# A change to a kernel

A Trainium2 kernel in raw Bass. Each change is traced through the code before it is run; then its result is given, and at the end why.

## The inputs

From the reference program:

~~~python
D_MODEL = 1024
BATCH = 1
SEQ = 256
DEPTH = 2
CHUNK = 64
Q_BLOCK = 128
HEAD_DIM = 64
EPS = 1e-6
ROPE_THETA = 500000.0
ROPE_DIMS = HEAD_DIM // 4
A_HEADS = 4
A_VDIM = 2 * HEAD_DIM
B_HEADS = 8
B_LEFT_CHUNKS = 8
B_BAND = (B_LEFT_CHUNKS + 1) * CHUNK
REL_CLIP = 128
C_HEADS = 8
BRANCH_WIDTH = 512
N_BRANCH = 3
PEER_HEADS = 8
N_KEYS = 128
N_EXPERTS = N_KEYS * N_KEYS
PEER_QDIM = 256
PEER_HALF = PEER_QDIM // 2
PEER_TOPK = 16
PEER_TOKEN_BLOCK = 128
A_QK_W = A_HEADS * 2 * HEAD_DIM
A_V_W = A_HEADS * A_VDIM
B_W = B_HEADS * HEAD_DIM
C_W = C_HEADS * HEAD_DIM
GATE_W = N_BRANCH * D_MODEL
SPLIT_SIZES = (A_QK_W, A_QK_W, A_V_W, B_W, B_W, B_W, C_W, C_W, C_W, GATE_W)
SPLIT_POINTS = tuple(int(v) for v in np.cumsum(SPLIT_SIZES)[:-1])
IN_COLS = sum(SPLIT_SIZES)
kernel_name = 'hybrid_diff_band_stickbreak_peer'
_drawn_inputs = setup_inputs
def setup_inputs(seed: int = 0) -> dict:
    key = jax.random.key(seed)
    ks = jax.random.split(key, 20)
    nrm = lambda k, shape, sc: jax.random.normal(k, shape, jnp.float32) * sc
    gain = lambda k, shape: 1.0 + 0.02 * jax.random.normal(k, shape, jnp.float32)
    return {
        'x': nrm(ks[0], (BATCH, SEQ, D_MODEL), 1.0),
        'norm1_g': gain(ks[1], (DEPTH, D_MODEL)),
        'w_in': nrm(ks[2], (DEPTH, D_MODEL, IN_COLS), D_MODEL ** -0.5),
        'a_qnorm_g': gain(ks[3], (DEPTH, HEAD_DIM)),
        'a_knorm_g': gain(ks[4], (DEPTH, HEAD_DIM)),
        'lam_q1': nrm(ks[5], (DEPTH, HEAD_DIM), 0.1),
        'lam_k1': nrm(ks[6], (DEPTH, HEAD_DIM), 0.1),
        'lam_q2': nrm(ks[7], (DEPTH, HEAD_DIM), 0.1),
        'lam_k2': nrm(ks[8], (DEPTH, HEAD_DIM), 0.1),
        'a_subln_g': gain(ks[9], (DEPTH, A_VDIM)),
        'b_qnorm_g': gain(ks[10], (DEPTH, HEAD_DIM)),
        'b_knorm_g': gain(ks[11], (DEPTH, HEAD_DIM)),
        'b_rel_bias': nrm(ks[12], (DEPTH, B_HEADS, 2 * REL_CLIP + 1), 0.1),
        'w_branch': nrm(ks[13], (DEPTH, N_BRANCH, BRANCH_WIDTH, D_MODEL), BRANCH_WIDTH ** -0.5),
        'w_out': nrm(ks[14], (DEPTH, D_MODEL, D_MODEL), D_MODEL ** -0.5),
        'norm2_g': gain(ks[15], (DEPTH, D_MODEL)),
        'peer_wq': nrm(ks[16], (DEPTH, D_MODEL, PEER_HEADS * PEER_QDIM), D_MODEL ** -0.5),
        'peer_subkeys': nrm(ks[17], (DEPTH, 2, PEER_HEADS, N_KEYS, PEER_HALF), PEER_HALF ** -0.5),
        'peer_u': nrm(ks[18], (DEPTH, N_EXPERTS, D_MODEL), D_MODEL ** -0.5),
        'peer_v': nrm(ks[19], (DEPTH, N_EXPERTS, D_MODEL), PEER_HEADS ** -0.5),
    }
def setup_inputs(seed=0):
    import zlib
    import numpy as np
    out = dict(_drawn_inputs(seed))
    spreads = {}
    factors = {'b_qnorm_g': 4.161, 'b_knorm_g': 4.197}
    for name, (base, spread) in spreads.items():
        noise = np.random.default_rng([zlib.crc32(name.encode()), seed]).standard_normal(out[name].shape)
        drawn = base * np.exp(spread * noise) if base else spread * noise
        out[name] = __import__('jax').numpy.asarray(drawn.astype(out[name].dtype))
    for name, factor in factors.items():
        out[name] = (out[name] * factor).astype(out[name].dtype)
    return out
~~~

## The kernel

This version passes the check below. Parts that the changes do not touch are left out, as marked.

~~~python
import math
from contextlib import ExitStack
import numpy as np
import concourse.bass as bass
from concourse import mybir
D, T, LAYERS = 1024, 256, 2
P = 128
TT = T // P
KC = D // P
HD = 64
A_HEADS, B_HEADS, C_HEADS = 4, 8, 8
PEER_HEADS, KEYS, TOPK = 8, 128, 16
REL = 128
SLOTS, SLOT = 4, 1024
N_QKV, N_GATE, N_BR, N_OUT, N_WQ = 36, 24, 12, 8, 16
# ... lines 16 to 34 stand in the diff
C_N1, C_N2, C_SUB, C_LAMI, C_OML, C_COS, C_SIN = 0, 8, 16, 17, 18, 19, 35
C_GAIN, C_LAM = 51, 307
N_PAR = 563
# ... lines 38 to 43 left out
class Signal:
    def __init__(self, sem, per_layer, start=0):
        self.sem, self.per_layer, self.start = sem, per_layer, start
    def at(self, layer, n):
        return layer * self.per_layer + (self.start + n)
# ... lines 49 to 51 left out
    def one(self, ins):
        self.n += 1
def build(nc, x_in, stream, w_u, w_v, subk, params, bias_in, out):
    F = mybir.dt.float32
    FR = mybir.dt.float32r
    U32 = mybir.dt.uint32
    BF = mybir.dt.bfloat16
# ... lines 59 to 62 left out
    with ctx:
        def sb(name, shape, dt=F):
            return ctx.enter_context(nc.sbuf_tensor(name, shape, dt))
        def sem(name):
            return ctx.enter_context(nc.semaphore(name))
        def overlay(*tensors):
            with ExitStack() as region:
                return [region.enter_context(nc.sbuf_tensor(n, shape, dt)) for n, shape, dt in tensors]
        ident = sb("ident", [P, P])
# ... lines 72 to 78 stand in the diff
        qk_rs = sb("qk_rs", [P, 8, 8])
        ya_ss = sb("ya_ss", [P, 2, 4])
        ya_rs = sb("ya_rs", [P, 2, 4])
# ... lines 82 to 105 stand in the diff
        arena = sb("arena", [P, KEYS * T])
        ps = ctx.enter_context(nc.psum_tensor("ps", [P, 8, 512], F))
        def view(off, *shape):
# ... lines 109 to 148 left out
        G = view(0, KEYS, T)
        htmp = view(TOK, 4, 512)
        par = view(PAR, N_PAR)
        strict, below, ones = (view(MASKS + P * k, P) for k in range(3))
        rope_t = view(ROPE, 2, 8, 16)
        lam_w = view(LAMW, 2, HD)
# ... lines 155 to 171 stand in the diff
        x_parked = Signal(sem("x_parked"), 1)
        par_loaded = Signal(sem("par_loaded"), 16)
        bias_loaded = Signal(sem("bias_loaded"), 16)
        subk_loaded = Signal(sem("subk_loaded"), 16)
        constants = sem("constants")
        layer_done = Signal(sem("layer_done"), 2, 2)
# ... lines 178 to 225 left out
        s_ready = Signal(sem("s_ready"), 8)
        best_ready = Signal(sem("best_ready"), 2)
        best_exp = Signal(sem("best_exp"), 2)
# ... lines 229 to 237 stand in the diff
        v_mm = Signal(sem("v_mm"), PAIRS, 2)
        dve_chain, act_chain, pool_chain = sem("dve_chain"), sem("act_chain"), sem("pool_chain")
        dve_loop = sem("dve_loop")
        seen_sp, seen_dve, seen_pool, seen_pe = sem("seen_sp"), sem("seen_dve"), sem("seen_pool"), sem("seen_pe")
# ... lines 242 to 262 left out
            n -= N_OUT
            return (pq_mm, n // 2 + 1) if n % 2 else (w_used, 45 + n // 2 + 1)
        SCORE_BANK = (2, 6)
# ... lines 266 to 271 stand in the diff
            par_, g = (c - 2) % 2, (c - 2) // 2
            return 0, par_, [par_ + 4 * g, par_ + 4 * g + 2]
        block = ctx.enter_context(nc.Block())
        @block.sync
        def _(sp):
            sp.dma_start(x[:], x_in).then_inc(x_loaded, 16)
            def load(layer, n, slot, source, signal=w_ready):
                sp.wait_ge(signal.sem, signal.at(layer, n))
                sp.sem_inc(seen_sp, 1)
                sp.dma_start(raw[:, slot, :], source).then_inc(w_loaded[slot].sem, 16)
            with sp.Fori(0, LAYERS) as layer:
# ... lines 283 to 287 left out
                def load_u(j, n, slot, signal=w_ready):
                    load(layer, n, slot, w_u[bass.ds(layer * KEYS + j, 1), :, :].rearrange("a p n -> p (a n)"), signal)
                def load_v(j, n, slot):
                    load(layer, n, slot, w_v[bass.ds(layer, 1), :, bass.ds(j, 1), :].rearrange(
                        "a p b n -> p (a b n)"))
                for i in range(SLOTS):
                    load_u(KEYS - N_EARLY + i, N_STREAM + i + 1 - SLOTS, i)
# ... lines 295 to 314 stand in the diff
                    for i in range(SLOTS):
                        load_v(r * SLOTS + (2 * LATE + i), r * SLOTS + (N_V + i + 1 - SLOTS), i)
            sp.wait_ge(layer_done.sem, layer_done.at(LAYERS, 0))
            sp.dma_start(out, x[:]).then_inc(stored, 16)
            sp.wait_ge(stored, 16)
        @block.gpsimd
        def _(pool):
            own = Count()
            def fill(t, value):
                own.one(nc.gpsimd.memset(t, value).then_inc(pool_chain, 1))
# ... lines 325 to 327 left out
            pool.wait_ge(pool_chain, own.n)
            own.one(nc.gpsimd.affine_select(out=ident[:], in_=ident[:], compare_op=ALU.not_equal, fill=1.0,
                                              base=0, pattern=[[-1, P]], channel_multiplier=1).then_inc(pool_chain, 1))
            own.one(nc.gpsimd.memset(blockmask[0:64, P + 64:2 * P], NEG).then_inc(pool_chain, 1))
            own.one(nc.gpsimd.iota(iota[:], pattern=[[1, P]], base=0, channel_multiplier=0,
                                     allow_small_or_imprecise_dtypes=True).then_inc(pool_chain, 1))
            pool.wait_ge(pool_chain, own.n)
            pool.sem_inc(constants, 1)
# ... lines 336 to 343 stand in the diff
                def inverse_root(dst, src, count, wait_for, n, ready):
                    pool.wait_ge(wait_for.sem, wait_for.at(layer, n))
                    pool.sem_inc(seen_pool, 1)
                    own.one(nc.gpsimd.tensor_scalar(dst, src, 1.0 / count, EPS, ALU.mult, ALU.add).then_inc(pool_chain, 1))
                    pool.wait_ge(pool_chain, own.n)
# ... lines 349 to 352 left out
                for mask in (ones, strict, below):
                    own.one(nc.gpsimd.memset(mask, 1.0).then_inc(pool_chain, 1))
                pool.wait_ge(pool_chain, own.n)
                own.one(nc.gpsimd.affine_select(out=strict, in_=strict, compare_op=ALU.is_gt, fill=0.0, base=0,
                                                pattern=[[1, P]], channel_multiplier=-1).then_inc(pool_chain, 1))
# ... lines 358 to 360 left out
                pool.sem_inc(seen_pool, 1)
                nc.gpsimd.tensor_tensor(bias[:], bias[:],
                                        blockmask[:].unsqueeze(1).broadcast_to([P, B_HEADS, 2 * P]),
                                        ALU.add).then_inc(bias_ready.sem, 1)
                def mask_keeps():
                    for i in range(2):
                        pool.wait_ge(logs_summed.sem, logs_summed.at(layer, i + 1))
                        pool.sem_inc(seen_pool, 1)
                        if i == 0:
                            pool.wait_ge(masks_ready.sem, masks_ready.at(layer, 1))
                            pool.sem_inc(seen_pool, 1)
# ... lines 372 to 381 left out
                    inverse_root(qk_rs[:, i, :], qk_ss[:, i, :], HD, ss_ready, i + 1, qkrs_ready)
                mask_keeps()
                for t in range(TT):
# ... lines 385 to 420 stand in the diff
        @block.tensor
        def _(pe):
            mm = nc.tensor.matmul
            for s in (h_mm, v_mm, g_mm):
                pe.sem_inc(s.sem, s.start)
            def product(out_, left, right, start, stop, group=False):
                mm(out_, left[0], right[0], start=start, stop=False, skip_group_check=group)
                mm(out_, left[0], right[1], start=False, stop=False, skip_group_check=group)
                return mm(out_, left[1], right[0], start=False, stop=stop, skip_group_check=group)
# ... lines 430 to 434 left out
            with pe.Fori(0, LAYERS) as layer:
# ... lines 436 to 531 left out
                def prob_transposes(i):
                    t, _ = by_head(i)
# ... lines 534 to 621 left out
                with pe.Fori(0, EARLY // 2) as r:
                    for k in range(2):
                        pe.wait_ge(early_gelu.sem, early_gelu.at(layer, r * 2 + (k - 1)))
                        for e in range(2):
                            pe.wait_ge(early_ready.sem, early_ready.at(layer, r * SLOTS + (2 * k + e + 1)))
                            for kc in range(KC):
                                last = product(ps[:, 2 + k, e * T:(e + 1) * T],
                                               [w[:, 2 * k + e, kc * P:(kc + 1) * P] for w in (w_hi, w_lo)],
# ... lines 630 to 666 stand in the diff
                        pe.wait_ge(w_ready.sem, w_ready.at(layer, n + (e + 1)))
                        for kc in range(KC):
                            last = product(ps[:, k, e * T:(e + 1) * T],
                                           [w[:, slot + e, kc * P:(kc + 1) * P] for w in (w_hi, w_lo)],
                                           [h[:, kc, :] for h in (hT_hi, hT_lo)], start=(kc == 0), stop=(kc == KC - 1))
                    last.then_inc(h_mm.sem, 1)
                def expert_out(p, k, slot, n, final=False):
                    pe.wait_ge(wgt_ready.sem, wgt_ready.at(layer, p + 1))
                    for e in range(2):
                        pe.wait_ge(w_ready.sem, w_ready.at(layer, n + (e + 1)))
                        for t in range(TT):
                            for half in range(2):
                                last = product(ps[:, 4 + 2 * t + half, :],
                                               [w[:, k, e * T + t * P:e * T + (t + 1) * P] for w in (wgt_hi, wgt_lo)],
                                               [w[:, slot + e, half * 512:(half + 1) * 512] for w in (w_hi, w_lo)],
# ... lines 682 to 691 stand in the diff
                    u_and_v(it * 2 + 2, 0)
                expert_out(LATE - 1, 1, 2, N_V - 2)
                with pe.Fori(0, KEPT // 2 - 1) as it:
                    for k in range(2):
                        expert_out(it * 2 + (LATE + k), k, 2 * k, it * SLOTS + (N_V + 2 * k))
                expert_out(PAIRS - 2, 0, 0, N_DVE - 4)
                expert_out(PAIRS - 1, 1, 2, N_DVE - 2, final=True)
        @block.scalar
# ... lines 700 to 706 stand in the diff
            with act.Fori(0, LAYERS) as layer:
                def load_small():
                    act.wait_ge(wgt_ready.sem, wgt_ready.at(layer, 0))
                    act.dma_start(par[:], params[bass.ds(layer, 1), :, :].rearrange("a p n -> p (a n)")
# ... lines 711 to 714 left out
                def split(n):
                    if n < SLOTS:
                        act.wait_ge(v_mm.sem, v_mm.at(layer, n // 2 - 1))
                    else:
                        sig, count = used(n - SLOTS)
                        act.wait_ge(sig.sem, sig.at(layer, count))
                    w = w_loaded[n % SLOTS]
                    act.wait_ge(w.sem, w.at(layer, 16 * (n // SLOTS + 1)))
                    f(w_hi[:, n % SLOTS, :], raw[:, n % SLOTS, :], ACT.Copy).then_inc(hi_ready.sem, 1)
# ... lines 724 to 803 left out
                def take_probT(i):
                    t, _ = by_head(i)
# ... lines 806 to 814 left out
                for i in range(16):
                    t, _ = by_head(i)
# ... lines 817 to 846 left out
                def split_e(slot, rnd, sig, count):
                    act.wait_ge(sig.sem, sig.at(layer, count))
                    act.wait_ge(w_loaded[slot].sem, w_loaded[slot].at(layer, rnd * 16 + 16))
                    f(w_hi[:, slot, :], raw[:, slot, :], ACT.Copy).then_inc(hi_ready.sem, 1)
                for n in range(N_WQ // 2):
# ... lines 852 to 858 left out
                    f(pqT[:, 2 * n:2 * n + 2, :], ps[:, 4 + n % 4, :].rearrange("p (a b) -> p a b", a=2),
                      ACT.Copy).then_inc(pq_ready.sem, 1)
                for n in range(8):
                    act.wait_ge(s_mm.sem, s_mm.at(layer, n + 1))
                    f(scores[:, n // 4, (n % 4) * 4:(n % 4) * 4 + 4, :],
                      ps[:, n, :].rearrange("p (a b) -> p a b", a=4), ACT.Copy).then_inc(s_ready.sem, 1)
                def early_pair(q, k, rnd, first=False):
                    for e in range(2):
                        sig, count = used(N_STREAM - 2 + e) if first else (early_mm, q)
                        split_e(2 * (1 - k) + e, rnd, sig, count)
                    act.wait_ge(early_mm.sem, early_mm.at(layer, q + 1))
                    at = KEYS - N_EARLY
                    f(G[:, at:at + 2, :] if first else G[:, bass.ds(q * 2 + at, 2), :],
                      ps[:, 2 + k, :].rearrange("p (a b) -> p a b", a=2), ACT.Gelu).then_inc(early_gelu.sem, 1)
# ... lines 873 to 879 left out
                early_pair(0, 0, N_STREAM // SLOTS, first=True)
                early_pairs(1, 10)
# ... lines 882 to 923 stand in the diff
                        experts(it * 2 + (k + 1), 1 - k)
                for e in range(2):
                    split_e(2 + e, FIRST + LATE - 1, h_mm, LATE)
                act.wait_ge(h_mm.sem, h_mm.at(layer, LATE))
                f(act_h[:, 1, :], ps[:, 1, :], ACT.Gelu).then_inc(gelu_ready.sem, 1)
                with act.Fori(0, KEPT // 2) as it:
                    for k in range(2):
                        for e in range(2):
                            split_e(2 * k + e, it + (FIRST + LATE), v_mm, it * 2 + (LATE - 1 + k))
                act.wait_ge(act_chain, own.n)
                act.sem_clear(act_chain)
                own.n = 0
        @block.vector
# ... lines 937 to 943 stand in the diff
            with dve.Fori(0, LAYERS) as layer:
                def split(n):
                    for i in n:
                        dve.wait_ge(hi_ready.sem, hi_ready.at(layer, i + 1))
                        v.tensor_tensor(w_lo[:, i % SLOTS, :], raw[:, i % SLOTS, :],
                                        w_hi[:, i % SLOTS, :].bitcast(F), ALU.subtract).then_inc(w_ready.sem, 1)
                def norm(which):
                    if which == 0:
                        split((2, 3))
                    for n in range(4):
# ... lines 954 to 956 left out
                        v.tensor_tensor(htmp[:, n, :].rearrange("p (a b) -> p a b", a=4),
                                        ps[:, n, :].rearrange("p (a b) -> p a b", a=4),
                                        gain.unsqueeze(2).broadcast_to([P, 4, P]), ALU.mult).then_inc(gained.sem, 1)
                    for n in range(4):
# ... lines 961 to 964 left out
                        v.tensor_tensor(lo, htmp[:, n, :].rearrange("p (a b) -> p a b", a=4), hi.bitcast(F),
                                        ALU.subtract).then_inc(hT_ready.sem, 1)
# ... lines 967 to 986 left out
                def head_norm(i):
# ... lines 988 to 995 left out
                    if ten < 2:
                        own.one(last.then_inc(dve_chain, 1))
                        dve.wait_ge(dve_chain, own.n)
                        pair = tok[:, ten, t, :].rearrange("p (h d) -> p h d", h=8)[:, :, 0:16].rearrange(
# ... lines 1000 to 1027 left out
                for i in range(2):
                    part = slice(3 * i, 3 * i + 3)
# ... lines 1030 to 1053 left out
                def score_max(i):
# ... lines 1055 to 1060 left out
                    add = (blockmask[:, off:off + n].unsqueeze(1).broadcast_to([P, 2, n]) if i < 8
# ... lines 1062 to 1066 left out
                def probabilities(i):
                    t, _ = by_head(i)
# ... lines 1069 to 1118 left out
                for u in range(12):
# ... lines 1120 to 1125 left out
                    part = merged[:, d0:d0 + 2, :]
# ... lines 1127 to 1153 left out
                def top(values, best, where_):
# ... lines 1155 to 1184 left out
                def places(t):
# ... lines 1186 to 1199 left out
                    for s, e in ((0, eq), (1, eq2)):
                        own.one(v.tensor_tensor(e[:], e[:], keys[:, :, s, :].unsqueeze(2).broadcast_to([P, 8, 16, 16]),
                                                  ALU.mult).then_inc(dve_chain, 1))
                    dve.wait_ge(dve_chain, own.n)
                    for s, e in ((0, eq), (1, eq2)):
                        own.one(v.tensor_reduce(rt_tok[:, t, s, :].rearrange("p (h k) -> p h k", h=8), e[:], AX.X,
                                                  ALU.add).then_inc(dve_chain, 1))
                def weights(t):
# ... lines 1208 to 1210 left out
                    own.one(v.tensor_reduce(gsum[:], bd[:, t, :].rearrange("p (h k) -> p h k", h=8), AX.X, ALU.add).then_inc(dve_chain, 1))
# ... lines 1212 to 1220 left out
                choose(1)
                weights(0)
                places(1)
# ... lines 1224 to 1261 stand in the diff
                    v.tensor_tensor(a, a, G[:, at, :], ALU.mult).then_inc(dve_loop, 1)
                    dve.wait_ge(dve_loop, 1)
                    dve.sem_inc(seen_dve, 1)
                    dve.wait_ge(v_mm.sem, v_mm.at(layer, p - 1))
                    v.tensor_copy(wgt_hi[:, k, :], act_h[:, k, :]).then_inc(dve_loop, 1)
                    dve.wait_ge(dve_loop, 2)
                    dve.sem_clear(dve_loop)
                    v.tensor_tensor(wgt_lo[:, k, :], act_h[:, k, :], wgt_hi[:, k, :].bitcast(F), ALU.subtract
# ... lines 1270 to 1285 stand in the diff
                        experts(it * 2 + (k + 1), 1 - k, bass.ds(it * 4 + 2 * (k + 1), 2))
# ... lines 1287 to 1293 stand in the diff
                        at = bass.ds(it * 4 + (2 * LATE + 2 * k), 2)
                        dve.wait_ge(v_mm.sem, v_mm.at(layer, it * 2 + (LATE + k - 1)))
                        v.tensor_copy(wgt_hi[:, k, :].rearrange("p (a b) -> p a b", a=2), G[:, at, :]
                                      ).then_inc(dve_loop, 1)
                        dve.wait_ge(dve_loop, 1)
                        dve.sem_clear(dve_loop)
                        v.tensor_tensor(wgt_lo[:, k, :].rearrange("p (a b) -> p a b", a=2), G[:, at, :],
                                        wgt_hi[:, k, :].bitcast(F).rearrange("p (a b) -> p a b", a=2), ALU.subtract
                                        ).then_inc(wgt_ready.sem, 1)
# ... lines 1303 to 1305 left out
                for t in range(TT):
                    v.tensor_copy(x[:, t, :].rearrange("p (a b) -> p a b", a=2), ps[:, 4 + 2 * t:6 + 2 * t, :]
                                  ).then_inc(layer_done.sem, 1)
                dve.wait_ge(dve_chain, own.n)
                dve.sem_clear(dve_chain)
# ... lines 1311 to 1365 left out
~~~

## The check

Each version is built for the chip and then run in the instruction-level simulator with its race detector on. The run must end, and the outputs must be finite and agree with the reference within bounds. A version can fail by a data race, a semaphore race, a deadlock, NaN or inf, wrong values, a read of memory that it has not written, or a refusal by the build. The simulator fills memory that was never written with NaN and refuses most reads of bytes that still belong to an earlier tile. The race detector takes semaphore waits and drains, with what follows from them, as order. Queue order serves between TensorE's matmuls and transposes, except in the row-tile case below; on another engine it does not order a compute instruction's write after an earlier compute instruction's read, whatever the distance. It also counts as data races, when nothing orders them, two engines on one PSUM bank and 32-partition quadrant, reads included; two matmuls from different row tiles of one tiling mode into one bank and quadrant; and two Pool instructions in which different Q7 cores both read or both write the same 16 partitions, the cores being counted from each operand's start partition. A wait on an engine's compute instruction covers its earlier compute instructions. Most reads of SBUF or PSUM bytes last written under another tensor's name are refused, padding included.

## Change 1, to the kernel above

~~~diff
--- before.py
+++ after.py
@@ -16,19 +16,20 @@
 N_STREAM = N_QKV + N_GATE + N_BR + N_OUT + N_WQ
 PAIRS = KEYS // 2
 EARLY = 18
-FILL = 8
+FILL = 32
 KEPT = FILL + EARLY
 LATE = PAIRS - KEPT
 N_EARLY = 2 * EARLY
 N_LAYER = N_STREAM + 4 * PAIRS
-N_HI = N_LAYER - 2 * FILL
-N_DVE = N_HI - N_EARLY
-N_V = N_STREAM + 4 * LATE
+N_POOL = N_EARLY + 2
+N_DVE = N_LAYER - N_POOL
+N_FILL = N_STREAM - 2
+N_LATE = N_FILL + 2 * FILL
+N_V = N_LATE + 4 * LATE
+GROUPS = T // 4
 ROUNDS = N_LAYER // SLOTS
 N_USED = 27 + 12 + 6 + 8
 UP_ORDER = (2, 1, 0)
-GROUP = 4
-FILL_AT, FILL_TAKEN = (3, 7), 7
 EPS = 1e-6
 SCALE = HD ** -0.5
 NEG = -1e30
@@ -72,7 +73,6 @@
         iota = sb("iota", [P, P])
         blockmask = sb("blockmask", [P, 2 * P])
         half_neg = sb("half_neg", [P, 8])
-        keys_b, = overlay(("keys_b", [P, 2, T], BF))
         ssq = sb("ssq", [P, 2])
         rstd = sb("rstd", [P, 2])
         qk_ss = sb("qk_ss", [P, 8, 8])
@@ -82,24 +82,15 @@
         lam = sb("lam", [P, 8])
         gsum = sb("gsum", [P, 8])
         ginv = sb("ginv", [P, 8])
-        sb("rest_of_keys_b", [P, 72])
         raw = sb("raw", [P, SLOTS, SLOT])
-        _, *hot = overlay(("at_w_hi", [P, SLOTS // 2, SLOT], F), ("hot_0", [P, 2, KEYS, GROUP], BF),
-                          ("hot_1", [P, 2, KEYS, GROUP], BF))
-        hT_full, = overlay(("hT_full", [P, KC, T], F))
         w_hi = sb("w_hi", [P, SLOTS, SLOT], FR)
-        _, hot_w_1, weight_parts = overlay(("at_w_lo", [P, SLOTS // 2, SLOT], F),
-                                           ("hot_w_1", [P, 3, KEYS, GROUP], BF), ("weight_parts", [P, 3, T], BF))
-        fill_h, = overlay(("fill_h", [P, 2, 512], F))
         w_lo = sb("w_lo", [P, SLOTS, SLOT], FR)
         hT_hi = sb("hT_hi", [P, KC, T], FR)
         hT_lo = sb("hT_lo", [P, KC, T], FR)
-        g_part_b = sb("g_part_b", [P, 2 * KEPT, 4])
-        hot_w_0, key_of = overlay(("hot_w_0", [P, 3, KEYS, GROUP], BF), ("key_of", [P, KEYS, GROUP], BF))
-        hot_w = (hot_w_0, hot_w_1)
+        hot = overlay(("hot_0", [P, 2, 4, KEYS], F), ("hot_1", [P, 2, 4, KEYS], F))
         wgt_hi, wgt_lo = overlay(("wgt_hi", [P, 2, 512], FR), ("wgt_lo", [P, 2, 512], FR))
         x = sb("x", [P, TT, D])
-        route, g_part_a = overlay(("route", [P, 3, T], F), ("g_part_a", [P, 2 * KEPT, 4], F))
+        route, = overlay(("route", [P, 3, T], F))
         act_h = sb("act_h", [P, 2, 512])
         _, m_hi, m_lo = overlay(("at_tok", [P, TOK + 8], F), ("m_hi", [P, KC, T], FR), ("m_lo", [P, KC, T], FR))
         _, y_hi, y_lo = overlay(("at_qkt", [P, QKT], F), ("y_hi", [P, 3, 4, T], FR), ("y_lo", [P, 3, 4, T], FR))
@@ -155,17 +146,15 @@
         nmax, rsum, rinv = (view(MRG + 384 + 32 * k, 16, 2) for k in range(3))
         x_loaded = sem("x_loaded")
         w_loaded = [Signal(sem(f"w_loaded{s}"), ROUNDS * 16) for s in range(SLOTS)]
-        hi_ready = Signal(sem("hi_ready"), N_HI, SLOTS)
+        hi_ready = Signal(sem("hi_ready"), N_LAYER, SLOTS)
         w_ready = Signal(sem("w_ready"), N_DVE, SLOTS)
-        early_ready = Signal(sem("early_ready"), N_EARLY)
+        early_ready = Signal(sem("early_ready"), N_POOL)
         early_mm = Signal(sem("early_mm"), EARLY)
         early_gelu = Signal(sem("early_gelu"), EARLY, 2)
-        full_ready = Signal(sem("full_ready"), 1)
-        fill_mm = Signal(sem("fill_mm"), FILL)
-        fill_gelu = Signal(sem("fill_gelu"), FILL, 2)
+        fill_mm = Signal(sem("fill_mm"), 2 * FILL)
+        fill_gelu = Signal(sem("fill_gelu"), FILL)
         fill_used = Signal(sem("fill_used"), FILL, 2)
-        part_ready = Signal(sem("part_ready"), 64)
-        part_used = Signal(sem("part_used"), 64, 2)
+        kept_done = Signal(sem("kept_done"), GROUPS, 4)
         w_used = Signal(sem("w_used"), N_USED)
         masks_ready = Signal(sem("masks_ready"), 1)
         y_split = Signal(sem("y_split"), 3)
@@ -229,9 +218,10 @@
         rt_ready = Signal(sem("rt_ready"), 2)
         rtT_mm = Signal(sem("rtT_mm"), 2)
         route_ready = Signal(sem("route_ready"), 2)
-        hot_ready = Signal(sem("hot_ready"), 64)
-        g_mm = Signal(sem("g_mm"), 64, 4)
-        g_ready = Signal(sem("g_ready"), 64, 4)
+        hot_ready = Signal(sem("hot_ready"), GROUPS)
+        hot_weighted = Signal(sem("hot_weighted"), GROUPS)
+        g_mm = Signal(sem("g_mm"), GROUPS, 4)
+        g_ready = Signal(sem("g_ready"), GROUPS, 4)
         h_mm = Signal(sem("h_mm"), LATE, 2)
         gelu_ready = Signal(sem("gelu_ready"), LATE, 2)
         wgt_ready = Signal(sem("wgt_ready"), PAIRS, 2)
@@ -266,6 +256,8 @@
         GATE_STEPS = (0, 1, 2, 3, 7, 8, 11, 12)
         def by_head(i):
             return (i % 8) // 4, i % 4
+        def fill_key(pair):
+            return KEYS - N_EARLY - 2 * (pair + 1)
         def c_heads(c):
             if c < 2:
                 return 1, c, [c + 2 * j for j in range(4)]
@@ -295,20 +287,20 @@
                 with sp.Fori(1, N_EARLY // SLOTS) as r:
                     for i in range(SLOTS):
                         load_u(r * SLOTS + (KEYS - N_EARLY + i), r * SLOTS + (i + 1 - SLOTS), i, early_ready)
+                for n in range(2 * FILL):
+                    if n < SLOTS + 2:
+                        load_u(fill_key(n // 2) + n % 2, N_EARLY + n + 1 - SLOTS, n % SLOTS, early_ready)
+                    else:
+                        load_u(fill_key(n // 2) + n % 2, N_FILL + n + 1 - SLOTS, n % SLOTS)
                 for i in range(SLOTS):
-                    load_u(2 * LATE + i, N_EARLY + i + 1 - SLOTS, i, early_ready)
-                with sp.Fori(1, 2 * FILL // SLOTS) as r:
-                    for i in range(SLOTS):
-                        load_u(r * SLOTS + (2 * LATE + i), r * 2 + (i // 2 - 1), i, fill_mm)
-                for i in range(SLOTS):
-                    load_u(i, FILL - 1 + i // 2, i, fill_mm)
+                    load_u(i, N_LATE + i + 1 - SLOTS, i)
                 for e in range(2):
-                    load_v(e, N_STREAM + 1 + e, e)
+                    load_v(e, N_LATE + 1 + e, e)
                 with sp.Fori(1, LATE - 1) as p:
                     for e in range(2):
-                        load_u(p * 2 + (2 + e), p * 4 + (N_STREAM - 1 + e), 2 + e)
+                        load_u(p * 2 + (2 + e), p * 4 + (N_LATE - 1 + e), 2 + e)
                     for e in range(2):
-                        load_v(p * 2 + e, p * 4 + (N_STREAM + 1 + e), e)
+                        load_v(p * 2 + e, p * 4 + (N_LATE + 1 + e), e)
                 for e in range(2):
                     load_v(2 * LATE - 2 + e, N_V - 5 + e, 2 + e)
                 with sp.Fori(0, KEPT // 2) as r:
@@ -336,8 +328,6 @@
             pool.wait_ge(pool_chain, own.n)
             pool.sem_clear(pool_chain)
             own.n = 0
-            for s in (part_used, fill_used):
-                pool.sem_inc(s.sem, s.start)
             with pool.Fori(0, LAYERS) as layer:
                 pool.wait_ge(layer_done.sem, layer_done.at(layer, 0))
                 pool.sem_inc(seen_pool, 1)
@@ -385,36 +375,17 @@
                     inverse_root(ya_rs[:, t, :], ya_ss[:, t, :], P, ya_ssr, t + 1, ya_rsr)
                 for t in range(TT):
                     inverse_root(rstd[:, t:t + 1], ssq[:, t:t + 1], D, squared, TT + t + 1, rstd_ready)
-                own.one(nc.gpsimd.memset(G[:, 2 * LATE:2 * (LATE + FILL), :], 1.0).then_inc(pool_chain, 1))
                 with pool.Fori(0, N_EARLY // SLOTS) as r:
                     for i in range(SLOTS):
                         pool.wait_ge(hi_ready.sem, hi_ready.at(layer, r * SLOTS + (N_STREAM + i + 1)))
                         pool.sem_inc(seen_pool, 1)
                         nc.gpsimd.tensor_tensor(w_lo[:, i, :], raw[:, i, :], w_hi[:, i, :].bitcast(F), ALU.subtract
                                                 ).then_inc(early_ready.sem, 1)
-                pool.wait_ge(early_mm.sem, early_mm.at(layer, EARLY - 1))
-                pool.sem_inc(seen_pool, 1)
-                nc.gpsimd.tensor_tensor(hT_full[:], hT_hi[:].bitcast(F), hT_lo[:].bitcast(F), ALU.add
-                                        ).then_inc(full_ready.sem, 1)
-                pool.wait_ge(pool_chain, own.n)
-                with pool.Fori(0, FILL // 2) as it:
-                    for k in range(2):
-                        for b in range(8):
-                            pool.wait_ge(part_ready.sem, part_ready.at(layer, it * 16 + (8 * k + b + 1)))
-                            pool.sem_inc(seen_pool, 1)
-                            kept = G[:, 2 * LATE:KEYS, bass.ds(it * 64 + (32 * k + 4 * b), 4)]
-                            nc.gpsimd.tensor_tensor(kept, kept, (g_part_a, g_part_b)[b % 2][:], ALU.mult
-                                                    ).then_inc(part_used.sem, 1)
-                            if b == FILL_TAKEN:
-                                pool.wait_ge(fill_gelu.sem, fill_gelu.at(layer, it * 2 + (k + 1)))
-                                pool.sem_inc(seen_pool, 1)
-                                pool.wait_ge(part_used.sem, part_used.at(layer, it * 16 + (8 * k + b + 1)))
-                                pool.sem_inc(seen_pool, 1)
-                                pair = G[:, bass.ds(it * 4 + (2 * LATE + 2 * k), 2), :]
-                                nc.gpsimd.tensor_tensor(pair, pair, fill_h[:, k, :].rearrange("p (a b) -> p a b", a=2),
-                                                        ALU.mult).then_inc(fill_used.sem, 1)
-                                pool.wait_ge(fill_used.sem, fill_used.at(layer, it * 2 + (k + 1)))
-                                pool.sem_inc(seen_pool, 1)
+                for e in range(2):
+                    pool.wait_ge(hi_ready.sem, hi_ready.at(layer, N_STREAM + N_EARLY + e + 1))
+                    pool.sem_inc(seen_pool, 1)
+                    nc.gpsimd.tensor_tensor(w_lo[:, e, :], raw[:, e, :], w_hi[:, e, :].bitcast(F), ALU.subtract
+                                            ).then_inc(early_ready.sem, 1)
                 pool.wait_ge(pool_chain, own.n)
                 pool.sem_clear(pool_chain)
                 own.n = 0
@@ -630,37 +601,46 @@
                                                [h[:, kc, :] for h in (hT_hi, hT_lo)], start=(kc == 0),
                                                stop=(kc == KC - 1))
                         last.then_inc(early_mm.sem, 1)
-                for t in range(TT):
+                def route_transposes(t):
                     pe.wait_ge(rt_ready.sem, rt_ready.at(layer, t + 1))
                     transposes(ps[:, t, :], rt_tok[:, t, :, :].rearrange("p a b -> p (a b)"), 3
                                ).then_inc(rtT_mm.sem, 1)
+                def gate_group(n, k):
+                    pe.wait_ge(hot_weighted.sem, hot_weighted.at(layer, n + 1))
+                    pe.wait_ge(g_ready.sem, g_ready.at(layer, n - 1))
+                    pe.wait_ge(kept_done.sem, kept_done.at(layer, n - 1))
+                    for q in range(4):
+                        last = mm(ps[:, k, q * P:(q + 1) * P], hot[k][:, 0, q, :], hot[k][:, 1, q, :],
+                                  start=True, stop=True)
+                    last.then_inc(g_mm.sem, 1)
+                def fill_slot(u, k, e, first=False):
+                    if first:
+                        pe.wait_ge(early_ready.sem, early_ready.at(layer, N_EARLY + e + 1))
+                    else:
+                        pe.wait_ge(w_ready.sem, w_ready.at(layer, u * 2 + (N_FILL + e + 1)))
+                    for kc in range(KC):
+                        last = product(ps[:, 2 + k, e * T:(e + 1) * T],
+                                       [w[:, 2 * k + e, kc * P:(kc + 1) * P] for w in (w_hi, w_lo)],
+                                       [h[:, kc, :] for h in (hT_hi, hT_lo)], start=(kc == 0), stop=(kc == KC - 1))
+                    last.then_inc(fill_mm.sem, 1)
+                def fill_pair(u, k):
+                    pe.wait_ge(fill_used.sem, fill_used.at(layer, u - 1))
+                    for e in range(2):
+                        fill_slot(u, k, e)
+                        gate_group(u * 2 + e, e)
+                route_transposes(0)
+                pe.wait_ge(early_gelu.sem, early_gelu.at(layer, EARLY - 1))
+                fill_slot(0, 0, 0, first=True)
+                route_transposes(1)
+                gate_group(0, 0)
+                fill_slot(0, 0, 1, first=True)
+                gate_group(1, 1)
                 pe.wait_ge(early_gelu.sem, early_gelu.at(layer, EARLY))
-                pe.wait_ge(route_ready.sem, route_ready.at(layer, 2))
-                pe.wait_ge(full_ready.sem, full_ready.at(layer, 1))
                 pe.sem_inc(seen_pe, 1)
-                with pe.Fori(0, FILL // 2) as it:
-                    for k in range(2):
-                        for b in range(8):
-                            group = b % 2
-                            pe.wait_ge(hot_ready.sem, hot_ready.at(layer, it * 16 + (8 * k + b + 1)))
-                            pe.wait_ge(g_ready.sem, g_ready.at(layer, it * 16 + (8 * k + b - 1)))
-                            for q in range(4):
-                                for part in range(3):
-                                    last = mm(ps[:, b % 2, q * P:(q + 1) * P],
-                                              hot_w[group][:, part, :, q],
-                                              hot[group][:, 1, :, q], start=(part == 0), stop=(part == 2))
-                            last.then_inc(g_mm.sem, 1)
-                            if b in FILL_AT:
-                                e = FILL_AT.index(b)
-                                w = w_loaded[2 * k + e]
-                                pe.wait_ge(fill_gelu.sem, fill_gelu.at(layer, it * 2 + (k - 1)))
-                                pe.wait_ge(w.sem, w.at(layer, it * 16 + 16 * ((N_STREAM + N_EARLY) // SLOTS + 1)))
-                                for kc in range(KC):
-                                    last = mm(ps[:, 2 + k, e * T:(e + 1) * T],
-                                              raw[:, 2 * k + e, kc * P:(kc + 1) * P], hT_full[:, kc, :],
-                                              start=(kc == 0), stop=(kc == KC - 1))
-                                if e == 1:
-                                    last.then_inc(fill_mm.sem, 1)
+                with pe.Fori(0, FILL // 2 - 1) as it:
+                    fill_pair(it * 2 + 1, 1)
+                    fill_pair(it * 2 + 2, 0)
+                fill_pair(FILL - 1, 1)
                 def hidden(p, k, slot, n):
                     pe.wait_ge(gelu_ready.sem, gelu_ready.at(layer, p - 1))
                     for e in range(2):
@@ -682,10 +662,11 @@
                                                start=False, stop=(final and e == 1), group=True)
                     last.then_inc(v_mm.sem, 1)
                 def u_and_v(p, k):
-                    hidden(p + 1, 1 - k, 2, p * 4 + (N_STREAM + 2))
-                    expert_out(p, k, 0, p * 4 + (N_STREAM + 4))
-                pe.wait_ge(g_ready.sem, g_ready.at(layer, 64))
-                hidden(0, 0, 0, N_STREAM)
+                    hidden(p + 1, 1 - k, 2, p * 4 + (N_LATE + 2))
+                    expert_out(p, k, 0, p * 4 + (N_LATE + 4))
+                pe.wait_ge(g_ready.sem, g_ready.at(layer, GROUPS))
+                pe.wait_ge(kept_done.sem, kept_done.at(layer, GROUPS))
+                hidden(0, 0, 0, N_LATE)
                 u_and_v(0, 0)
                 with pe.Fori(0, LATE // 2 - 1) as it:
                     u_and_v(it * 2 + 1, 1)
@@ -700,7 +681,7 @@
         def _(act):
             f = nc.scalar.activation
             own = Count()
-            for s in (g_ready, gelu_ready, hi_ready, early_gelu, fill_gelu):
+            for s in (g_ready, gelu_ready, hi_ready, early_gelu):
                 act.sem_inc(s.sem, s.start)
             act.wait_ge(x_loaded, 16)
             act.wait_ge(constants, 1)
@@ -882,42 +863,62 @@
                 exponents(0)
                 early_pairs(11, EARLY - 12)
                 exponents(1)
+                def fill_split(n, sig, count):
+                    split_e(n % SLOTS, (N_STREAM + N_EARLY + n) // SLOTS, sig, count)
+                for e in range(2):
+                    fill_split(e, early_mm, EARLY - 1)
                 act.wait_ge(early_mm.sem, early_mm.at(layer, EARLY))
                 f(G[:, KEYS - 2:KEYS, :], ps[:, 3, :].rearrange("p (a b) -> p a b", a=2), ACT.Gelu
                   ).then_inc(early_gelu.sem, 1)
+                for e in range(2):
+                    fill_split(2 + e, early_mm, EARLY)
                 for t in range(TT):
                     act.wait_ge(rtT_mm.sem, rtT_mm.at(layer, t + 1))
                     f(route[:, :, t * P:(t + 1) * P], ps[:, t, 0:3 * P].rearrange("p (a b) -> p a b", a=3),
                       ACT.Copy).then_inc(route_ready.sem, 1)
-                with act.Fori(0, FILL // 2) as it:
-                    for k in range(2):
-                        for b in range(8):
-                            act.wait_ge(g_mm.sem, g_mm.at(layer, it * 16 + (8 * k + b + 1)))
-                            act.wait_ge(part_used.sem, part_used.at(layer, it * 16 + (8 * k + b - 1)))
-                            tokens = ps[:, b % 2, :].rearrange("p (t j) -> p j t", t=4)
-                            f((g_part_a, g_part_b)[b % 2][:], tokens[:, 2 * LATE:KEYS, :], ACT.Copy
-                              ).then_inc(part_ready.sem, 1)
-                            f(G[:, 0:2 * LATE, bass.ds(it * 64 + (32 * k + 4 * b), 4)], tokens[:, 0:2 * LATE, :],
-                              ACT.Copy).then_inc(g_ready.sem, 1)
-                            if b == FILL_TAKEN:
-                                act.wait_ge(fill_mm.sem, fill_mm.at(layer, it * 2 + (k + 1)))
-                                act.wait_ge(fill_used.sem, fill_used.at(layer, it * 2 + (k - 1)))
-                                f(fill_h[:, k, :], ps[:, 2 + k, :], ACT.Gelu).then_inc(fill_gelu.sem, 1)
+                act.wait_ge(route_ready.sem, route_ready.at(layer, 2))
+                def weigh_hot(n):
+                    act.wait_ge(hot_ready.sem, hot_ready.at(layer, n + 1))
+                    for q in range(4):
+                        row = hot[n % 2][:, 0, q, :]
+                        last = f(row, row, ACT.Copy, scale=route[:, 2, 4 * n + q:4 * n + q + 1])
+                    last.then_inc(hot_weighted.sem, 1)
+                def take_group(n):
+                    act.wait_ge(g_mm.sem, g_mm.at(layer, n + 1))
+                    top = fill_key(n // 2 - 1)
+                    f(G[:, 0:top, 4 * n:4 * n + 4],
+                      ps[:, n % 2, :].rearrange("p (t j) -> p j t", t=4)[:, 0:top, :], ACT.Copy
+                      ).then_inc(g_ready.sem, 1)
+                for n in range(2):
+                    weigh_hot(n)
+                for u in range(FILL):
+                    built = 8 * (u + 1)
+                    fill_split(2 * u + 4, fill_mm, 2 * u + 1)
+                    take_group(2 * u)
+                    if u < FILL - 1:
+                        weigh_hot(2 * u + 2)
+                    act.wait_ge(fill_mm.sem, fill_mm.at(layer, 2 * u + 2))
+                    hidden_ = ps[:, 2 + u % 2, :].rearrange("p (a b) -> p a b", a=2)
+                    last = f(hidden_[:, :, 0:built], hidden_[:, :, 0:built], ACT.Gelu)
+                    if built < T:
+                        last = f(G[:, fill_key(u):fill_key(u) + 2, built:T], hidden_[:, :, built:T], ACT.Gelu)
+                    last.then_inc(fill_gelu.sem, 1)
+                    fill_split(2 * u + 5, fill_mm, 2 * u + 2)
+                    take_group(2 * u + 1)
+                    if u < FILL - 1:
+                        weigh_hot(2 * u + 3)
                 FIRST = (N_STREAM + N_EARLY + 2 * FILL) // SLOTS
                 def experts(p, k, first=False):
                     rnd = p + FIRST
-                    for e in range(2):
-                        sig, count = (fill_mm, FILL) if first else (h_mm, p + 1)
-                        split_e(2 + e, rnd, sig, count)
+                    if not first:
+                        for e in range(2):
+                            split_e(2 + e, rnd, h_mm, p + 1)
                     act.wait_ge(h_mm.sem, h_mm.at(layer, p + 1))
                     act.wait_ge(wgt_ready.sem, wgt_ready.at(layer, p - 1))
                     f(act_h[:, k, :], ps[:, k, :], ACT.Gelu).then_inc(gelu_ready.sem, 1)
                     for e in range(2):
                         sig, count = (h_mm, 1) if first else (v_mm, p)
                         split_e(e, rnd + 1, sig, count)
-                for e in range(2):
-                    split_e(e, FIRST, fill_mm, FILL)
-                act.wait_ge(part_used.sem, part_used.at(layer, 64))
                 experts(0, 0, first=True)
                 with act.Fori(0, LATE // 2 - 1) as it:
                     for k in range(2):
@@ -937,7 +938,7 @@
         def _(dve):
             v = nc.vector
             own = Count()
-            for s in (wgt_ready, layer_done, w_ready):
+            for s in (wgt_ready, layer_done, w_ready, fill_used, kept_done):
                 dve.sem_inc(s.sem, s.start)
             dve.wait_ge(x_loaded, 16)
             dve.wait_ge(constants, 1)
@@ -1224,38 +1225,46 @@
                 weights(1)
                 dve.wait_ge(x_parked.sem, x_parked.at(layer, 1))
                 dve.sem_inc(seen_dve, 1)
-                own.one(v.tensor_copy(key_of[:], iota[:].unsqueeze(2).broadcast_to([P, KEYS, GROUP])
-                                      ).then_inc(dve_chain, 1))
-                dve.wait_ge(early_mm.sem, early_mm.at(layer, EARLY))
-                dve.sem_inc(seen_dve, 1)
+                def split_e(n, slot):
+                    dve.wait_ge(hi_ready.sem, hi_ready.at(layer, n + (N_POOL + 1)))
+                    v.tensor_tensor(w_lo[:, slot, :], raw[:, slot, :], w_hi[:, slot, :].bitcast(F), ALU.subtract
+                                    ).then_inc(w_ready.sem, 1)
+                def make_hot(n):
+                    tokens = slice(4 * n, 4 * n + 4)
+                    v.tensor_tensor(hot[n % 2][:], iota[:].unsqueeze(1).unsqueeze(1).broadcast_to([P, 2, 4, KEYS]),
+                                    route[:, 0:2, tokens].unsqueeze(3).broadcast_to([P, 2, 4, KEYS]),
+                                    ALU.is_equal).then_inc(hot_ready.sem, 1)
+                def keep(n):
+                    dve.wait_ge(g_mm.sem, g_mm.at(layer, n + 1))
+                    top = fill_key(n // 2 - 1)
+                    kept = G[:, top:KEYS, 4 * n:4 * n + 4]
+                    v.tensor_tensor(kept, kept, ps[:, n % 2, :].rearrange("p (t j) -> p j t", t=4)[:, top:KEYS, :],
+                                    ALU.mult).then_inc(kept_done.sem, 1)
+                def weigh_fill(u):
+                    built = 8 * (u + 1)
+                    dve.wait_ge(g_ready.sem, g_ready.at(layer, 2 * u + 2))
+                    dve.wait_ge(fill_gelu.sem, fill_gelu.at(layer, u + 1))
+                    pair = G[:, fill_key(u):fill_key(u) + 2, 0:built]
+                    v.tensor_tensor(pair, pair, ps[:, 2 + u % 2, :].rearrange("p (a b) -> p a b", a=2)[:, :, 0:built],
+                                    ALU.mult).then_inc(fill_used.sem, 1)
+                split_e(N_FILL + 2, 2)
                 dve.wait_ge(route_ready.sem, route_ready.at(layer, 2))
                 dve.sem_inc(seen_dve, 1)
-                own.one(v.tensor_copy(keys_b[:], route[:, 0:2, :]).then_inc(dve_chain, 1))
-                for part in range(3):
-                    dve.wait_ge(dve_chain, own.n)
-                    own.one(v.tensor_copy(weight_parts[:, part, :], route[:, 2, :]).then_inc(dve_chain, 1))
-                    if part < 2:
-                        dve.wait_ge(dve_chain, own.n)
-                        own.one(v.tensor_tensor(route[:, 2, :], route[:, 2, :], weight_parts[:, part, :],
-                                                ALU.subtract).then_inc(dve_chain, 1))
-                dve.wait_ge(dve_chain, own.n)
-                with dve.Fori(0, T // (2 * GROUP)) as it:
-                    for k in range(2):
-                        tokens = bass.ds(it * (2 * GROUP) + k * GROUP, GROUP)
-                        dve.wait_ge(g_mm.sem, g_mm.at(layer, it * 2 + (k - 1)))
-                        dve.sem_inc(seen_dve, 1)
-                        v.tensor_tensor(hot[k][:], key_of[:].unsqueeze(1).broadcast_to([P, 2, KEYS, GROUP]),
-                                        keys_b[:, :, tokens].unsqueeze(2).broadcast_to([P, 2, KEYS, GROUP]),
-                                        ALU.is_equal).then_inc(dve_loop, 1)
-                        dve.wait_ge(dve_loop, 1)
-                        dve.sem_clear(dve_loop)
-                        v.tensor_tensor(hot_w[k][:], hot[k][:, 0:1, :, :].broadcast_to([P, 3, KEYS, GROUP]),
-                                        weight_parts[:, :, tokens].unsqueeze(2).broadcast_to([P, 3, KEYS, GROUP]),
-                                        ALU.mult).then_inc(hot_ready.sem, 1)
-                def split_e(n, slot):
-                    dve.wait_ge(hi_ready.sem, hi_ready.at(layer, n + (N_EARLY + 1)))
-                    v.tensor_tensor(w_lo[:, slot, :], raw[:, slot, :], w_hi[:, slot, :].bitcast(F), ALU.subtract
-                                    ).then_inc(w_ready.sem, 1)
+                for n in range(2):
+                    make_hot(n)
+                dve.wait_ge(early_gelu.sem, early_gelu.at(layer, EARLY))
+                for u in range(FILL):
+                    last_pair = u == FILL - 1
+                    keep(2 * u)
+                    if not last_pair:
+                        make_hot(2 * u + 2)
+                    split_e(N_FILL + 2 * u + 3, (2 * u + 3) % SLOTS)
+                    keep(2 * u + 1)
+                    if not last_pair:
+                        make_hot(2 * u + 3)
+                    weigh_fill(u)
+                    if not last_pair:
+                        split_e(N_FILL + 2 * u + 4, (2 * u + 4) % SLOTS)
                 def weigh(p, k, at):
                     dve.wait_ge(gelu_ready.sem, gelu_ready.at(layer, p + 1))
                     a = act_h[:, k, :].rearrange("p (a b) -> p a b", a=2)
@@ -1270,16 +1279,10 @@
                                     ).then_inc(wgt_ready.sem, 1)
                 def experts(p, k, at):
                     for e in range(2):
-                        split_e(p * 4 + (N_STREAM + 2 + e), 2 + e)
+                        split_e(p * 4 + (N_LATE + 2 + e), 2 + e)
                     weigh(p, k, at)
                     for e in range(2):
-                        split_e(p * 4 + (N_STREAM + 4 + e), e)
-                dve.wait_ge(g_ready.sem, g_ready.at(layer, 64))
-                dve.sem_inc(seen_dve, 1)
-                dve.wait_ge(fill_used.sem, fill_used.at(layer, FILL))
-                dve.sem_inc(seen_dve, 1)
-                for e in range(2):
-                    split_e(N_STREAM + e, e)
+                        split_e(p * 4 + (N_LATE + 4 + e), e)
                 experts(0, 0, slice(0, 2))
                 with dve.Fori(0, LATE // 2 - 1) as it:
                     for k in range(2):
@@ -1287,7 +1290,8 @@
                 for e in range(2):
                     split_e(N_V - 2 + e, 2 + e)
                 weigh(LATE - 1, 1, slice(2 * LATE - 2, 2 * LATE))
-                dve.wait_ge(part_used.sem, part_used.at(layer, 64))
+                dve.wait_ge(kept_done.sem, kept_done.at(layer, GROUPS))
+                dve.wait_ge(fill_used.sem, fill_used.at(layer, FILL))
                 dve.sem_inc(seen_dve, 1)
                 with dve.Fori(0, KEPT // 2) as it:
                     for k in range(2):
~~~

### Trace

1. The diff, hunk by hunk.
   - Constants: FILL 32, KEPT 50, LATE 14, N_POOL 38, N_DVE 314, N_FILL 94, N_LATE 158, N_V 214, GROUPS 64.
   - SBUF: `keys_b`, `hot_w`, `fill_h`, `hT_full` and both `g_part` tensors go. `hot` (fp32) now lies under `wgt_hi/lo`, and `route` lies alone under `act_h`.
   - Semaphores: `kept_done` and `hot_weighted` are new, `part_*` and `full_ready` go, and several counts change.
   - SP: fill loads are unrolled and late loads are renumbered.
   - Pool: the memset, the full sum and the kept multiplies go, and two w_lo splits are added.
   - PE: fill products use hi/lo slots into banks 2/3. Gate groups go into banks 0/1.
   - ACT: fill splits, `weigh_hot`, `take_group`, and Gelu in place in PSUM.
   - DVE: `make_hot`, `keep`, `weigh_fill` and splits. Late-stage indices change.

2. Space and overlays. Each `hot` tensor is 2*4*128*4 = 4096 bytes, so two fill the 8192 bytes of `wgt_hi` and `wgt_lo`. `route` takes 3072 bytes under the 4096 of `act_h`. Other allocations only shrink. `hot` is written whole by `make_hot` before any read, and `wgt_hi` is written before PE reads it. No space fault appears.

3. Do the split counts agree? `hi_ready` gets 96 + 36 + 64 + 28 + 128 = 352 = N_LAYER. `early_ready` gets 36 + 2 = 38. `w_ready` gets 96 + 62 + 28 + 128 = 314 = N_DVE. DVE `split_e(N_FILL + 2, 2)` waits for hi 96+38+1 = 135, which is fill slot n=2 (132+3). It makes w_ready 97, and PE pair 1 waits for 2+94+0+1 = 97. At u=31 DVE splits 94+65 = 159 = N_LATE+1, so late slots 0 and 1 are covered. ACT reaches n = 67, so the skipped split under `if not first` is accounted for.

4. Are raw slots reloaded safely? Fill n=0 waits for early_ready 33, n=4 for 37 and n=5 for 38 (the two Pool splits). n=6 waits for w_ready 97, and n=63 for 94+60 = 154, which is n=59. The first late load waits for 155, which is n=60. The first V load waits for 159, the late U split of slot 0. At p=13, `N_V - 5 + e` = 209+e, the last U splits in slots 2 and 3. Each wait names the previous occupant.

5. Is w_hi overwritten too early? `fill_split(2 * u + 4, fill_mm, 2 * u + 1)` waits for the product of slot 2u. n=0,1 wait for early_mm 17 and n=2,3 for 18. Those are the last readers of the slots.

6. Is there a cycle of waits at the start? PE: fill slot 0, group 0 (hot_weighted 1), slot 1, group 1. ACT needs only hot_ready 1 and 2 for the first weights. DVE gives them after route_ready 2, which needs the two transposes. The second transpose waits for rt_ready 2, made before them. At u=0 ACT takes group 0, weighs hot 2 (after DVE keep 0), waits for fill_mm 2, runs Gelu and takes group 1. DVE then has g_ready 2 and fill_gelu 1. At u=1, n=6 and n=7 need w_ready 97 and 98, both already issued. At u=2, n=8 needs the split of n=4, issued at the end of DVE u=0. No cycle is found.

7. Are G values right? At u=0, pair 0 is keys 90, 91. `take_group(0)` copies rows 0:92, `keep(0)` multiplies rows 92:128. Gelu goes to rows 90:92, tokens 8:256, and `weigh_fill(0)` multiplies tokens 0:8. Groups 2 and 3 then copy 0:90 and multiply 90:128. At u=15 the pair is 60, 61 and built is 128. At u=31 the pair is 28, 29 and built is 256, so no Gelu goes to G. Every row gets exactly one product. Does `keep(2)` see the Gelu of pair 0? DVE already waited for fill_gelu 1 in `weigh_fill(0)`.

8. G rows overlie the arena. The first write waits for g_mm 1, behind both route transposes and hot_weighted, thus behind hot_ready and DVE's earlier instructions. The left-out arena readers cannot be checked one by one, but this chain covers DVE and PE.

9. Banks 2 and 3. Fill pair u waits for fill_used at u-1, which covers pair u-2, the former owner of its bank. `weigh_fill` waits for fill_gelu, so ACT's access precedes DVE's. ACT's Gelu of a bank waits for fill_mm 2u+2, after both halves. The start of half e=1 clears bits, not data, and half e=0 is complete. These banks are ordered.

10. Banks 0 and 1: who reads a gate group? ACT:
    `act.wait_ge(g_mm.sem, g_mm.at(layer, n + 1))`, then Copy from `ps[:, n % 2, :]`.
    DVE, in `keep`:
    `dve.wait_ge(g_mm.sem, g_mm.at(layer, n + 1))`, then `tensor_tensor(kept, kept, ps[:, n % 2, :]...)`.
    Take n=0: both wait for value 4+1 = 5, both read bank 0 on all 128 partitions. Is there some other order between them? ACT's `take_group(0)` has no wait on `kept_done`. `weigh_hot(2)`, which follows DVE's `keep(0)` through hot_ready 3, comes only after `take_group(0)` in ACT's queue. DVE's `keep(0)` has no wait on `g_ready`. DVE's first g_ready wait is in `weigh_fill(0)`, after `keep(1)`. Its `early_gelu` wait reaches only ACT's work before the groups.

11. The same at a middle trip and the last. At n=30, ACT waits for g_mm 31 and DVE for g_mm 31, both on bank 0. At n=63, both wait for 64 on bank 1. For odd n, ACT has the Gelu in front of `take_group(2u+1)`, and that waits for fill_mm 2u+2, not for `keep(2u+1)`. The waits on `g_ready` and `kept_done` in `gate_group` only hold back PE until both readers are done.

12. Does the difference in columns or rows help? Both read all 512 columns' token groups, only different j. The Trainium skill's PSUM page says collisions go by bank and 32-partition quadrant, that ScalarE-read with VectorE-read is included, and that colliding reads return wrong data. The replaced code had one reader of these banks, ACT, and Pool multiplied from SBUF parts.

13. Remaining places. `make_hot(2u+2)` follows `keep(2u)`, whose g_mm wait frees hot. `scale=route[:, 2, ...]` is a [P, 1] operand, legal on ACT. The DVE pattern has three free dimensions. Late parities hold with LATE even, and the V stage waits for kept_done 64 and fill_used 32.

14. Weighing. Counts, slot reuse and values hold together. The unordered pair of ACT and DVE reads of one PSUM bank is present for each of 64 groups, and no printed wait closes it. It would be met at the first gate group of layer 0, before any output. The forecast is a data race, a PSUM bank conflict.

Verdict before the run: it fails with a data race (chance of passing: 4 in 100).

### Result

The version failed with a data race.

~~~text
PsumBankConflict: PSUM bank conflict (core 0): Activation READ(ps) and the earlier DVE READ(ps) both use PSUM bank 0, partitions 0-31, and nothing orders them: the earlier instruction is DVE instruction #578 and engine Activation is only synchronized with DVE instructions through #577.
Prior Instruction I-8669 : DVE TensorTensor wait:S[g_mm]>=R[DVE_tmp_8666] out=[dt.float32@arena_set+23552:[[32768, 128], [256, 36], [1, 4]]] in=[dt.float32@arena_set+23552:[[32768, 128], [256, 36], [1, 4]], dt.float32@ps_set+92:[[4096, 128], [1, 36], [128, 4]]] op=AluOpType.mult  update:S[kept_done]++1
Current Instruction I-6329 : ACT Activation wait:S[g_mm]>=R[Activation_tmp_6326] out=[dt.float32@arena_set:[[32768, 128], [256, 92], [1, 4]]] in=[dt.float32@ps_set:[[4096, 128], [1, 92], [128, 4]], 0, 1, 0] func=ActivationFunctionType.Copy  update:S[g_ready]++1
~~~

## Trying a fix

Steps 10 and 11 found it: DVE I-8669 (`keep(0)`) and ACT I-6329 (`take_group(0)`) read bank 0 after `g_mm` alone. `keep` must wait for `g_ready` of its own group; `take_group` already waits for that group's `g_mm`, so one line serves all 64.

~~~diff
--- before.py
+++ after.py
@@ -1236,5 +1236,5 @@
                                     ALU.is_equal).then_inc(hot_ready.sem, 1)
                 def keep(n):
-                    dve.wait_ge(g_mm.sem, g_mm.at(layer, n + 1))
+                    dve.wait_ge(g_ready.sem, g_ready.at(layer, n + 1))
                     top = fill_key(n // 2 - 1)
                     kept = G[:, top:KEYS, 4 * n:4 * n + 4]
~~~

`keep(n)` now follows `take_group(n)`, and through it `g_mm`, so reuse of `hot` stays ordered. No count or space changes. The new risk is a cycle: `take_group(2u)` precedes `weigh_hot(2u+2)`, and `take_group(2u+1)` needs only `make_hot(2u+2)` and splits that DVE issues before `keep(2u+1)`, so none closes. What remains is a second fault hidden behind the first group, perhaps against a left-out arena reader. Chance of passing: 83 in 100.

The patched version passed the check.

The pass confirms that the order `take_group(n)` before `keep(n)` closes the bank conflict, and no second fault shows; the patched version was not run on a chip. It is a cure: the two reads can no longer overlap. It also gives up some other overlap: `keep(2u+1)` and, where there is one, the `make_hot(2u+3)` behind it in DVE's queue now wait for the Gelu and the split that stand before `take_group(2u+1)` in ACT's queue. The forecast's "needs only" is too narrow: before `take_group(2u+1)`, PE also waits for `kept_done` and `fill_used`, from earlier DVE work. No other place needs mending.

## Why change 1 failed

The rule goes by bank and 32-partition quadrant, reads included; the check states it, and so does the Trainium skill's PSUM page. Before the change ACT was the one reader of these gate banks. A chip would be harmed whenever the reads overlap: the page measured ScalarE-read against VectorE-read raising `PSUM_COLLISION` on 20 of 20 executes, and colliding readers mostly get wrong data. This kernel on a chip: not run.

The trace in hindsight. The trace's forecast was right. Step 10 decided it: it set the two equal `g_mm` waits side by side and excluded `hot_ready` 3, `g_ready` and `early_gelu` as an order. Step 11 rightly extended this to later groups.

Step 12 has a false phrase: "Both read all 512 columns' token groups". For group 0, ACT reads 92*4 = 368 columns and DVE 36*4 = 144. The sets are disjoint and only together make 512. The conclusion holds, since columns do not enter the rule.

In step 8, "The first write waits for g_mm 1" holds only for rows of `G` below 92. The early Gelus write rows 92 to 127 before that, behind `early_mm`, as they did before the change.

Step 8 left the arena readers that are not printed partly unchecked. The patched version keeps those accesses and passes the check, which settles that doubt for the simulator only. The trace named no second fault.

To carry over. When a change gives a PSUM bank and 32-partition quadrant a second engine, even one that only reads, look for a wait or a chain of waits that orders the two engines' accesses against each other. A shared wait on the matmul does not, and neither do disjoint columns.
